# A change to a kernel

A Trainium2 kernel in Tile. Each change is traced through the code before it is run; then its result is given, and at the end why.

## The inputs

From the reference program:

~~~python
D_MODEL = 2048
BATCH = 1
SEQ = 1024
DEPTH = 1
PLE_DIM = 256
D_MIX = D_MODEL
D_GLA = D_MIX // 2
D_SB = D_MIX - D_GLA
GLA_HEADS = 4
GLA_DK = (D_GLA // 2) // GLA_HEADS
GLA_DV = D_GLA // GLA_HEADS
GLA_GATE_RANK = 16
GLA_TAU = 16.0
GLA_CHUNK = 64
SB_HEADS = 8
SB_DH = D_SB // SB_HEADS
SB_BLOCK = 128
EPS = 1e-6
GLA_QK = GLA_HEADS * GLA_DK
SPLITS = [GLA_QK, GLA_QK, D_GLA, D_GLA, GLA_GATE_RANK, D_SB, D_SB, D_SB, D_SB]
D_IN = sum(SPLITS)
kernel_name = "hybrid_gla_stickbreaking_parallel_heads"
_drawn_inputs = setup_inputs
def setup_inputs(seed: int = 0) -> dict:
    key = jax.random.key(seed)
    ks = jax.random.split(key, 12)
    f32 = jnp.float32
    x = jax.random.normal(ks[0], (BATCH, SEQ, D_MODEL), f32)
    p = jax.random.normal(ks[1], (DEPTH, BATCH, SEQ, PLE_DIM), f32)
    g_pre = 1.0 + 0.02 * jax.random.normal(ks[2], (DEPTH, D_MODEL), f32)
    w_in = jax.random.normal(ks[3], (DEPTH, D_MODEL, D_IN), f32) * D_MODEL ** -0.5
    w_a2 = jax.random.normal(ks[4], (DEPTH, GLA_GATE_RANK, GLA_QK), f32) * GLA_GATE_RANK ** -0.5
    b_a = 0.1 * jax.random.normal(ks[5], (DEPTH, GLA_QK), f32)
    g_gla_head = 1.0 + 0.02 * jax.random.normal(ks[6], (DEPTH, GLA_DV), f32)
    w_out = jax.random.normal(ks[7], (DEPTH, D_MIX, D_MODEL), f32) * D_MIX ** -0.5
    g_post = 1.0 + 0.02 * jax.random.normal(ks[8], (DEPTH, D_MODEL), f32)
    w_ple_gate = jax.random.normal(ks[9], (DEPTH, D_MODEL, D_MODEL), f32) * D_MODEL ** -0.5
    b_ple_gate = 0.02 * jax.random.normal(ks[10], (DEPTH, D_MODEL), f32)
    w_ple_proj = jax.random.normal(ks[11], (DEPTH, PLE_DIM, D_MODEL), f32) * PLE_DIM ** -0.5
    return {"x": x, "p": p, "g_pre": g_pre, "w_in": w_in, "w_a2": w_a2, "b_a": b_a,
            "g_gla_head": g_gla_head, "w_out": w_out, "g_post": g_post,
            "w_ple_gate": w_ple_gate, "b_ple_gate": b_ple_gate, "w_ple_proj": w_ple_proj}
def setup_inputs(seed=0):
    import zlib
    import numpy as np
    out = dict(_drawn_inputs(seed))
    spreads = {}
    factors = {}
    for name, (base, spread) in spreads.items():
        noise = np.random.default_rng([zlib.crc32(name.encode()), seed]).standard_normal(out[name].shape)
        drawn = base * np.exp(spread * noise) if base else spread * noise
        out[name] = __import__('jax').numpy.asarray(drawn.astype(out[name].dtype))
    for name, factor in factors.items():
        out[name] = (out[name] * factor).astype(out[name].dtype)
    return out
~~~

## The kernel

This version passes the check below. Parts that the changes do not touch are left out, as marked.

~~~python
from collections import deque
import functools
import heapq
import itertools
import numpy as np
import concourse.bass as bass
from concourse import mybir
from concourse._compat import with_exitstack
F32 = mybir.dt.float32
F32R = mybir.dt.float32r
U8 = mybir.dt.uint8
U16 = mybir.dt.uint16
AF = mybir.ActivationFunctionType
ALU = mybir.AluOpType
P = 128
D = 2048
T = 1024
HT = 512
KT = D // P
HALVES = (0, 1)
GLA_HEADS = 4
SB_HEADS = 8
DK = 128
TAU = 16.0
EPS = 1e-6
PLE = 256
LEVELS = (64, 32, 16, 8, 4, 2, 1)
OFF_GQ, OFF_GK, OFF_GV, OFF_GG, OFF_LR = 0, 512, 1024, 2048, 3072
OFF_SQ, OFF_SK, OFF_SV, OFF_SG = 3088, 4112, 5136, 6160
def unit_offsets():
    offs = []
    for h in range(GLA_HEADS):
        offs += [OFF_GK + P * h, OFF_GQ + P * h, OFF_GV + 2 * P * h, OFF_GV + 2 * P * h + P]
    for h in range(SB_HEADS):
        offs += [OFF_SK + P * h, OFF_SQ + P * h, OFF_SV + P * h]
    return offs
RATE_GLA = 1.0
W0, W1, W2 = 3, 6, 1
RATE_SB = 0.9
W3 = 10
V_MID, V_END, VW = ("X", "X"), ("E", "E"), 3
L1, L2, PERIOD = 8, 8, 5
W = 2 * HT
KP = KT // 2
LAG = 10
RATE_BG = 0.5
RATE_TAIL = 1.1
LAST_11 = 4
PACE_QKV, PACE_TAIL = 15, 4
@with_exitstack
def layer(ctx, tc, xT, w_in, w_gate, w_lr, w_a2, b_a, g_pre, g_head, w_out, g_post,
          w_g, b_g, w_p, pT, ident, masks, sel_in, out):
    nc = tc.nc
    V, A, G, PE = nc.vector, nc.scalar, nc.gpsimd, nc.tensor
    dma = nc.sync.dma_start
    dma2 = nc.sync.dma_start
    const = ctx.enter_context(tc.tile_pool(name="const", bufs=1))
    def gap(pool, n):
        pool.tile([P, n // 4], F32, name=f"gap{len(gaps)}")
        gaps.append(n)
    gaps = []
    gap(const, 128)
    act = ctx.enter_context(tc.tile_pool(name="act", bufs=1))
    top = ctx.enter_context(tc.tile_pool(name="top", bufs=1, side="right"))
    gap(top, 224)
    w_open = tc.tile_pool(name="w", bufs=4, side="right")
    wpool = w_open.__enter__()
    dram = ctx.enter_context(tc.tile_pool(name="dram", bufs=1, space=bass.MemoryType.DRAM))
    psum = ctx.enter_context(tc.tile_pool(name="psum", bufs=1, space=bass.MemoryType.PSUM))
    serial = [0]
    def nm(base):
        serial[0] += 1
        return f"{base}_{serial[0]}"
    def ps(tag):
        bufs = {"dn": 4, "z": 2, "t": 1, "o": 1}[tag]
        return psum.tile([P, HT], F32, tag=tag, name=nm(tag), bufs=bufs)
    def load_const(ap, dt=F32):
        t = const.tile(list(ap.shape), dt, name=nm("c"))
        dma(t, ap)
        return t
    def mm(o, lhsT, rhs, start, stop):
        PE.matmul(o, lhsT, rhs, start=start, stop=stop)
    def f(t):
        return t.bitcast(F32)
    A.preload_act_table_set("natural_log_exp_and_others")
    gpre_s = load_const(g_pre)
    gap(const, 192)
    ones_r = const.tile([P, P], F32R, name="ones_r")
    def split(hi, lo, src, eng=None):
        A.activation(hi, src, AF.Copy)
        (eng or V).tensor_tensor(lo, src, f(hi), op=ALU.subtract)
    def raw_tile():
        return wpool.tile([P, HT], F32, tag="raw", name=nm("raw"), bufs=2)
    new_raw = [raw_tile]
    turn_raw = [0]
    lo_eng = [V]
    def wload(src):
        n = src.shape[-1]
        with tc.high_priority(offset=700):
            raw = new_raw[turn_raw[0] % len(new_raw)]()
            turn_raw[0] += 1
            hi = wpool.tile([P, HT], F32R, tag="hi", name=nm("hi"))
            lo = wpool.tile([P, HT], F32R, tag="lo", name=nm("lo"))
            dma(raw[:, :n], src)
            split(hi[:, :n], lo[:, :n], raw[:, :n], lo_eng[turn_raw[0] % len(lo_eng)])
        return hi, lo
    def act_wide(hf, kp):
        return (act.tile([P, W], F32R, tag=f"h{hf}_{kp}", name=nm("ah")),
                act.tile([P, W], F32R, tag=f"l{hf}_{kp}", name=nm("al")))
    def part(t, k):
        return t[:, (k % 2) * HT:(k % 2 + 1) * HT]
    def parts(pairs):
        return [tuple(part(t, i) for t in pair) for pair in pairs for i in range(2)]
    def dense(wsrc, acts, halves, evac):
        out_ps = {hf: ps("dn") for hf in halves}
        for q in range(KT // 4):
            hi, lo = wload(wsrc[q])
            for kk in range(4):
                k = 4 * q + kk
                sl = slice(kk * P, (kk + 1) * P)
                for hf in halves:
                    ah, al = acts[hf][k]
                    mm(out_ps[hf], hi[:, sl], ah, k == 0, False)
                    mm(out_ps[hf], lo[:, sl], ah, False, False)
                    mm(out_ps[hf], hi[:, sl], al, False, k == KT - 1)
                if k < KT - 1:
                    step()
        for hf in halves:
            with tc.high_priority(offset=300):
                evac(hf, out_ps[hf])
        step()
    urgent, jobs, beside = deque(), deque(), deque()
    rate = [0.0, 0.0]
    pace = [0, PACE_QKV]
    def advance(queue):
        while queue:
            if next(queue[0], None) is not None:
                return True
            queue.popleft()
        return False
    def step():
        advance(urgent)
        pace[0] += 1
        if pace[0] % pace[1] == 0:
            advance(beside)
        rate[0] += rate[1]
        while rate[0] >= 1.0:
            rate[0] -= 1.0
            advance(jobs)
    def column_sums(z, src, hi, lo):
        split(hi, lo, src)
        mm(z, ones_r, hi, True, False)
        mm(z, ones_r, lo, False, True)
    def rsqrt_mean(acc, n, dst, new):
        z = ps("z")
        column_sums(z, acc, new(F32R), new(F32R))
        a, y, t = new(), new(), new()
        V.tensor_scalar(a, z, 1.0 / n, EPS, op0=ALU.mult, op1=ALU.add)
        A.activation(y, a, AF.Ln)
        A.activation(y, y, AF.Exp, scale=-0.5)
        V.tensor_tensor(t, y, y, op=ALU.mult)
        V.tensor_tensor(t, t, a, op=ALU.mult)
        V.tensor_scalar(t, t, -0.5, 1.5, op0=ALU.mult, op1=ALU.add)
        V.tensor_tensor(dst, y, t, op=ALU.mult)
    def new_rstd(hf):
        return const.tile([P, HT], F32, tag=f"rstd{hf}", name=nm("rstd"))
    rstd = {}
    def U(n):
        return [w_in[n, q] for q in range(4)]
    x_act = {hf: [None] * KT for hf in HALVES}
    pair = {}
    acc = {}
    lr_ps = {0: ps("t"), 1: ps("o")}
    first = [{hf: ps("dn") for hf in HALVES} for _ in range(2)]
    with tc.tile_pool(name="start", bufs=1) as sp:
        ones = sp.tile([P, P], F32, name="ones")
        V.memset(ones, 1.0)
        V.tensor_copy(ones_r, ones)
        warm = ps("z")
        for _ in range(14):
            mm(warm[:, :P], ones, ones, True, True)
        lr_raw = sp.tile([P, KT, 16], F32, name="lr_raw")
        lr_w = sp.tile([P, KT, 32], F32, name="lr_w")
        dma(lr_raw, w_lr)
        G.memset(lr_w, 0.0)
        V.tensor_tensor(lr_w[:, :, :16], lr_raw,
                        gpre_s.rearrange("p (k o) -> p k o", o=1).to_broadcast([P, KT, 16]), op=ALU.mult)
        raws = {hf: [] for hf in HALVES}
        squares_left = deque()
        def square(hf, k, raw):
            if k == 0:
                acc[hf] = sp.tile([P, HT], F32, name=f"acc{hf}")
                A.activation(acc[hf], raw, AF.Square)
                return
            sq = sp.tile([P, HT], F32, tag=f"sq{hf}", name=nm("sq"), bufs=2)
            A.activation(sq, raw, AF.Square)
            (V if hf == 0 else G).tensor_tensor(acc[hf], sq, acc[hf], op=ALU.add)
        for q in range(4):
            w = [wload(w_in[n, q]) for n in range(2)]
            for kk in range(4):
                k = 4 * q + kk
                sl = slice(kk * P, (kk + 1) * P)
                for hf in HALVES:
                    raw = sp.tile([P, HT], F32, tag="xraw", name=nm("xraw"), bufs=20)
                    dma(raw, part(xT[hf, k // 2], k))
                    raws[hf].append(raw)
                    if k % 2 == 0:
                        pair[hf] = act_wide(hf, k // 2)
                    ah, al = (part(t, k) for t in pair[hf])
                    x_act[hf][k] = (ah, al)
                    A.activation(ah, raw, AF.Copy, scale=gpre_s[:, k:k + 1])
                    V.scalar_tensor_tensor(al, raw, gpre_s[:, k:k + 1], f(ah), op0=ALU.mult,
                                           op1=ALU.subtract)
                    squares_left.append((hf, k, raw))
                    if len(squares_left) > LAG:
                        square(*squares_left.popleft())
                    for n in range(2):
                        mm(first[n][hf], w[n][0][:, sl], ah, k == 0, False)
                        mm(first[n][hf], w[n][1][:, sl], ah, False, False)
                        mm(first[n][hf], w[n][0][:, sl], al, False, k == KT - 1)
                    if kk == 3:
                        for g in range(4):
                            PE.matmul(lr_ps[hf][32 * g:32 * g + 32], lr_w[:, 4 * q + g], raws[hf][4 * q + g],
                                      start=q == 0, stop=q == 3, tile_position=(0, 32 * g))
        idn, gpost_s, bg_s, ba_s, ghead_s = (load_const(a) for a in (ident, g_post, b_g, b_a, g_head))
        gap(const, 64)
        while squares_left:
            square(*squares_left.popleft())
        with tc.high_priority(offset=300):
            for hf in HALVES:
                rstd[hf] = new_rstd(hf)
                rsqrt_mean(acc[hf], D, rstd[hf],
                           lambda dt=F32: sp.tile([P, HT], dt, tag="rs", name=nm("rs"), bufs=5))
    o_d = [[dram.tile([P, W], F32, name=f"o_d{kp}_{hf}") for kp in range(KP)] for hf in HALVES]
    og_d = [[dram.tile([P, W], F32, name=f"og_d{n}_{hf}") for n in range(KP)] for hf in HALVES]
    keep = ctx.enter_context(tc.tile_pool(name="keep", bufs=1, reuse_waits="tile"))
    with tc.tile_pool(name="att", bufs=1, reuse_waits="tile") as ap:
        BUFS = {"u": 12, "E": 2, "X": 2, "s": 2, "q": 1, "v": 1, "b": 1, "st": 2, "o": 1, "eb": 4}
        GLA_BUFS = {"a2": 1, "a2h": 1, "a2c": 1, "lr": 1, "kt": 1, "o2": 1, "mask": 1}
        SB_BUFS = {"E2": 2, "s2": 2}
        own = [tc.tile_pool(name="gla", bufs=1, reuse_waits="tile")]
        own.append(own[0].__enter__())
        def to_sb():
            own[0].__exit__(None, None, None)
            own[0] = tc.tile_pool(name="sb", bufs=1, reuse_waits="tile")
            own[1] = own[0].__enter__()
        def at(tag, shape=(P, HT), dt=F32):
            pool, bufs = (ap, BUFS[tag]) if tag in BUFS else (own[1], {**GLA_BUFS, **SB_BUFS}[tag])
            return pool.tile(list(shape), dt, tag=tag, name=nm(tag), bufs=bufs)
        eb_gap = []
        lrT = at("lr", dt=F32R)
        mask_s = at("mask", (P, P + 640), U8)[:, :P + 512]
        sel = at("E")
        dma(sel[:, :P + 2], sel_in)
        sel_r = at("X", (P, P), F32R)
        V.tensor_copy(sel_r, sel[:, :P])
        pick = const.tile([P, 2], F32, name="pick")
        gap(const, 224)
        V.tensor_copy(pick, sel[:, P:P + 2])
        mask_f = at("E")
        dma(mask_f, masks)
        V.tensor_copy(mask_s[:, P:], mask_f)
        V.tensor_copy(mask_s[:, :P], idn)
        def evac_plain(dst, scale=None):
            def go(hf, p):
                dst[hf] = at("u")
                if scale is None:
                    V.tensor_tensor(dst[hf], p, rstd[hf], op=ALU.mult)
                else:
                    V.scalar_tensor_tensor(dst[hf], p, scale, rstd[hf], op0=ALU.mult, op1=ALU.mult)
            return go
        def evac_turned(dst, parts):
            def go(hf, p):
                vt = at("v")
                V.tensor_tensor(vt, p, rstd[hf], op=ALU.mult)
                if parts == 1:
                    dst[hf] = at("u")
                else:
                    dst[hf] = (at("u", dt=F32R), at("u", dt=F32R))
                urgent.append(turn(vt, dst[hf], parts))
            return go
        def turn_by_dma(src, n, mid, tag):
            pl = at(mid, (P, 2 * n), U16)
            A.activation(pl.rearrange("p (two n) -> p two n", two=2),
                         src.bitcast(U16)[:, :2 * n].rearrange("p (n two) -> p two n", two=2), AF.Copy)
            tt = at(tag, (P, 2 * n), U16)
            nc.sync.dma_start(tt.rearrange("p (c t) -> p c t", t=P), pl, transpose=True)
            return tt.rearrange("p (two c t) -> p two c t", two=2, t=P)
        def turn(vt, dst, parts):
            w = turn_by_dma(vt, HT, V_MID[parts - 1], V_END[parts - 1])
            for _ in range(VW):
                yield 1
            full = dst if parts == 1 else at("o")
            V.tensor_copy(full.bitcast(U16).rearrange("p (c t two) -> p two c t", c=4, two=2), w)
            if parts == 2:
                split(*dst, full)
            yield 1
        def ch(t, c):
            return t[:, c * P:(c + 1) * P]
        def gla(h, kp, qp, vp):
            while urgent:
                yield 1
            a2, a2h, a2c = at("a2", (P, P)), at("a2h", (P, P), F32R), at("a2c", (P, P), F32R)
            dma2(a2, w_a2[:, h * P:(h + 1) * P])
            split(a2h, a2, a2)
            V.tensor_scalar(a2, a2, pick[:, 1:2], None, op0=ALU.mult)
            V.scalar_tensor_tensor(a2c, f(a2h), pick[:, 0:1], a2, op0=ALU.mult, op1=ALU.add)
            S = None
            for hf in HALVES:
                rows = slice(64 * hf, 64 * hf + 64)
                k, q = kp[hf], qp[hf]
                lg = ps("z")
                mm(lg, a2c[rows], lrT[rows], True, True)
                bias = ba_s[:, h:h + 1]
                b = at("b")
                V.tensor_scalar(b, lg, bias, 0.0, op0=ALU.add, op1=ALU.min)
                e = at("E")
                A.activation(e, lg, AF.Abs, bias=bias)
                A.activation(e, e, AF.Exp, scale=-1.0)
                A.activation(e, e, AF.Ln, bias=1.0)
                V.tensor_tensor(b, b, e, op=ALU.subtract)
                for c in range(4):
                    V.tensor_tensor_scan(ch(b, c), ch(b, c), ch(b, c), initial=0.0,
                                         op0=ALU.add, op1=ALU.bypass)
                sc = at("s")
                G.memset(sc, 0.0)
                qe = at("q")
                A.activation(qe, b, AF.Exp, scale=1.0 / TAU)
                b3 = b.rearrange("p (c t) -> p c t", c=4)
                if not eb_gap:
                    eb_gap.append(gap(ap, 128))
                eb = at("eb", (P, 4))
                V.tensor_copy(eb, qe[:, P - 1::P])
# ... lines 334 to 341 left out
                def cut(t, hl):
                    r = t.rearrange("p (n two h) -> p n two h", two=2, h=hl)
                    return r[:, :, 0, :], r[:, :, 1, :]
                def factors(hl):
                    n = HT // (2 * hl)
                    b_lo, b_hi = cut(b, hl)
                    ref = b_lo[:, :, hl - 1:hl].to_broadcast([P, n, hl])
# ... lines 349 to 358 left out
                def upper(t, hl):
                    r = t.rearrange("p (c n two h) -> p c n two h", c=4, two=2, h=hl)
                    return r[:, :, :, 1, :]
                def mask(i, hl):
                    n = 64 // hl
                    m = mask_s[:, P + i * 64:P + (i + 1) * 64].rearrange("p (o n h) -> p o n h", o=1, h=hl)
                    return m.to_broadcast([P, 4, n, hl])
                def level(li, x):
                    hl = LEVELS[li]
                    z = ps("z")
                    n = P - hl
                    for c in range(4):
                        mm(z[:n, c * 64:(c + 1) * 64].rearrange("p (n h) -> p n h", h=hl), ch(x, c)[:, :n],
                           cut(ch(x, c), hl)[1], True, True)
                    V.copy_predicated(upper(sc[:n], hl), mask(li, hl)[:n],
                                      z[:n, :256].rearrange("p (c n h) -> p c n h", c=4, h=hl))
                def sums(src):
                    n = src.shape[-1]
                    hi, lo = at("X", dt=F32R), at("E", dt=F32R)
                    split(hi[:, :n], lo[:, :n], src)
                    return hi[:, :n], lo[:, :n]
                def add_up(hi, lo):
                    n = hi.shape[-1]
                    z = ps("z")
                    mm(z[:, :n], ones_r, hi, True, False)
                    mm(z[:, :n], ones_r, lo, False, True)
                    return z
                def prep_diag():
                    e = at("E")
                    V.tensor_tensor(e, k, q, op=ALU.mult)
                    return sums(e)
                def put_diag(x):
                    c4 = "p (c t) -> p c t"
                    V.copy_predicated(sc.rearrange(c4, c=4),
                                      mask_s[:, :P].rearrange(c4, c=1).to_broadcast([P, 4, P]),
                                      add_up(*x).rearrange(c4, c=4))
                def prep_one():
                    e = at("E", (P, 256))
                    b_lo, b_hi = (v[:, :, 0] for v in cut(b, 1))
                    V.tensor_tensor(e, b_hi, b_lo, op=ALU.subtract)
                    A.activation(e, e, AF.Exp, scale=1.0 / TAU)
                    V.tensor_tensor(e, e, cut(k, 1)[0][:, :, 0], op=ALU.mult)
                    V.tensor_tensor(e, e, cut(q, 1)[1][:, :, 0], op=ALU.mult)
                    return sums(e)
                def put_one(x):
                    z = add_up(*x)[:, :256].rearrange("p (c n h) -> p c n h", c=4, h=1)
                    V.copy_predicated(upper(sc, 1), mask(6, 1), z)
                def prep_two():
                    x_lo, x_hi = cut(factors(2), 2)
                    e = at("E")
                    e3 = e.rearrange("p (s n h) -> p s n h", s=2, h=2)
                    V.tensor_tensor(e3[:, 0], x_lo, x_hi, op=ALU.mult)
                    V.tensor_tensor(e3[:, 1], x_lo[:, :, ::-1], x_hi, op=ALU.mult)
                    return sums(e)
                def put_two(x):
                    z = add_up(*x).rearrange("p (s c n h) -> p s c n h", s=2, c=4, h=2)
                    V.copy_predicated(upper(sc, 2), mask(5, 2), z[:, 0])
                    V.copy_predicated(upper(sc, 2), mask(7, 2), z[:, 1])
# ... lines 417 to 428 left out
                for i in range(len(terms)):
                    if i + 1 < len(terms):
                        xs.append(terms[i + 1][0]())
                    for _ in range(W2 if i < 4 else 1):
                        yield 1
                    terms[i][1](xs[i])
                    yield 1
                ot = (at("o"), at("o2"))
                for pr in range(2):
                    op = ps("o").rearrange("p (v t) -> p v t", v=2)
                    for c in (2 * pr, 2 * pr + 1):
# ... lines 440 to 444 left out
                        if not (hf == 1 and c == 3):
# ... lines 446 to 449 left out
                            if S is None:
                                A.activation(S1, ds[:, :256], AF.Copy)
                            else:
                                V.scalar_tensor_tensor(S1, S, eb[:, c:c + 1], ds[:, :256],
                                                       op0=ALU.mult, op1=ALU.add)
                            S = S1
# ... lines 456 to 466 left out
                tags = iter("XEXEX")
                rsqrt_mean(sq, 256, r, lambda dt=F32: at(next(tags), dt=dt))
                for dv in range(2):
                    V.scalar_tensor_tensor(ot[dv], ot[dv], ghead_s[:, dv:dv + 1], r,
                                           op0=ALU.mult, op1=ALU.mult)
                    dma2(part(o_d[hf][h], dv), ot[dv])
        def sb():
# ... lines 474 to 476 left out
            def pause(n):
                for _ in range(n):
                    tick[0] += 1
                    while later and later[0][0] <= tick[0]:
                        heapq.heappop(later)[2]()
                    yield 1
            def at_tick(t, fn):
                heapq.heappush(later, (tick[0] + t, len(order), fn))
                order.append(0)
            order = []
            items = [(hf, pr, c0) for hf in HALVES for pr in range(2)
                     for c0 in range(HT * hf, -1, -HT)]
            for h in range(SB_HEADS):
                while h not in sb_ready or (h == 0 and urgent):
                    yield from pause(1)
                kp, qp, vp = sb_ready.pop(h)
                if h == 0:
                    to_sb()
                kh, kl, qs, carry, accum = {}, {}, {}, {}, {}
                for hf, tag in ((0, "b"), (1, "q")):
                    kh[hf] = at(tag, dt=F32R)
                    kl[hf] = at("u", dt=F32R)
                    split(kh[hf], kl[hf], kp[hf])
                    yield from pause(1)
                def query(hf, qi):
                    if (hf, qi) not in qs and qi < 4:
                        t = at("st", (P, 256), F32R)
                        split(t[:, :P], t[:, P:], ch(qp[hf], qi))
                        qs[hf, qi] = t
                    return qs.get((hf, qi))
                def scores(hf, qi, c0):
                    S = (4 * hf + qi + 1) * P
                    n = min(S, c0 + HT) - c0
                    z = ps("z")
                    t, kf = query(hf, qi), c0 // HT
                    mm(z[:, :n], t[:, :P], kh[kf][:, :n], True, False)
                    mm(z[:, :n], t[:, :P], kl[kf][:, :n], False, False)
                    mm(z[:, :n], t[:, P:], kh[kf][:, :n], False, True)
                    query(hf, qi + 1)
                    kq = at("X", (P, HT + 64))[:, :HT + 1]
                    tag = "E2" if qi % 2 else "E"
                    sg = at(tag)
                    A.activation(kq[:, :n], z[:, :n], AF.Sigmoid, scale=-scale)
                    A.activation(sg[:, :n], z[:, :n], AF.Sigmoid, scale=scale)
                    if c0 == HT * hf:
                        G.memset(kq[:, n:n + 1], 1.0)
                        for t, fill in ((kq, 1.0), (sg, 0.0)):
                            G.affine_select(out=t[:, n - P:n], in_=t[:, n - P:n],
                                            pattern=[[-1, P]], compare_op=ALU.is_gt,
                                            fill=fill, base=0, channel_multiplier=1)
                    else:
                        V.tensor_copy(kq[:, n:n + 1], carry[qi])
                    rev = kq[:, 0:n][:, ::-1]
                    V.tensor_tensor_scan(rev, rev, rev, initial=kq[:, n:n + 1],
                                         op0=ALU.mult, op1=ALU.bypass)
                    if c0 > 0:
                        carry[qi] = at("eb", (P, 4))[:, 0:1]
                        V.tensor_copy(carry[qi], kq[:, 0:1])
                    V.tensor_tensor(sg[:, :n], sg[:, :n], kq[:, 1:n + 1], op=ALU.mult)
                    return turn_by_dma(sg, n, "X", tag), n
                def turned(out, g, parts):
                    wt = at("v")
                    to = wt.bitcast(U16).rearrange("p (i j t two) -> p two i j t", i=2, j=2, two=2)
                    n = 0
                    for j, (w, wn) in enumerate(parts):
                        m = min(2, wn // P - 2 * g)
                        if m > 0:
                            V.tensor_copy(to[:, :, :m, j], w[:, :, 2 * g:2 * g + m])
                            n = max(n, 256 * (m - 1) + P * (j + 1))
                    wh, wl = at("s", dt=F32R), at("s2", dt=F32R)
                    split(wh[:, :n], wl[:, :n], wt[:, :n])
                    out.extend((wh, wl, n))
                def values(h, vp, accum, item, g, last, w):
                    hf, pr, c0 = item
                    if hf not in accum:
                        accum[hf] = ps("ot"[hf])
                    op, (wh, wl, n) = accum[hf], w
                    for i in range(2):
                        m = min(256, n - 256 * i)
                        reg = op[:, pr * 256:pr * 256 + m]
                        c = 2 * g + i
                        vh, vl = (ch(x, c) for x in vp[c0 // HT])
                        wi = slice(256 * i, 256 * i + m)
                        begin = c0 == HT * hf and c == 0
                        mm(reg, vh, wh[:, wi], begin, False)
                        mm(reg, vl, wh[:, wi], False, False)
                        mm(reg, vh, wl[:, wi], False, last and i == 1)
                    if last and pr == 1:
                        ot = at("o")
                        o4 = ot.rearrange("p (a j t) -> p a j t", a=2, j=2)
                        a4 = op.rearrange("p (a j t) -> p a j t", a=2, j=2)
                        for j in range(2):
                            A.activation(o4[:, :, j], a4[:, :, 1 - j], AF.Copy)
                        dma2(part(o_d[hf][4 + h // 2], h), ot)
                for item in items:
                    hf, pr, c0 = item
                    rows = [scores(hf, 2 * pr, c0)]
                    yield from pause(1)
                    rows.insert(0, scores(hf, 2 * pr + 1, c0))
                    groups = rows[0][1] // 256
                    for g in range(groups):
                        w = []
                        at_tick(L1 + 2 * g, functools.partial(turned, w, g, rows))
                        at_tick(L1 + L2 + 2 * g, functools.partial(
                            values, h, vp, accum, item, g, c0 == 0 and g == groups - 1, w))
                    yield from pause(PERIOD)
            while later:
                yield from pause(1)
        sb_ready = {}
        def low_rank(hf):
            rows, rest = slice(64 * hf, 64 * hf + 64), slice(64 * hf + 32, 64 * hf + 64)
            t, hi, lo = at("v"), at("s", dt=F32R), at("s", dt=F32R)
            V.tensor_tensor(t, lr_ps[hf], rstd[hf], op=ALU.mult)
            split(hi, lo, t)
            for _ in range(W3):
                yield 1
            z = ps("z")
            mm(z, sel_r, hi, True, False)
            mm(z, sel_r, lo, False, True)
            A.activation(lrT[rows], z[rows], AF.Copy)
            V.tensor_tensor(lrT[rest], z[rest], f(lrT[rest]), op=ALU.subtract)
        sx_d = {n: [dram.tile([P, W], F32, name=f"{n}x_d{i}") for i in range(4)] for n in ("S1", "S2", "S3", "S4")}
        def x_sums():
            def x_part(hf, k):
                t = at("u")
                dma2(t, part(xT[hf, k // 2], k))
                return t
            def keep(name, k, t):
                dma2(part(sx_d[name][k // 2], k), t)
            for k in range(8):
                g, g8 = gpre_s[:, k:k + 1], gpre_s[:, k + 8:k + 9]
                s1, a21 = x_part(1, k + 8), x_part(1, k)
                A.activation(s1, s1, AF.Copy, scale=g8)
                V.scalar_tensor_tensor(s1, a21, g, s1, op0=ALU.mult, op1=ALU.add)
                keep("S1", k, s1)
                yield 1
                a11 = x_part(0, k)
                A.activation(a11, a11, AF.Copy, scale=g)
                V.scalar_tensor_tensor(a21, a21, g, a11, op0=ALU.mult, op1=ALU.subtract)
                keep("S3", k, a21)
                yield 1
                V.tensor_tensor(a11, a11, s1, op=ALU.subtract)
                keep("S2", k, a11)
                yield 1
                a12 = x_part(0, k + 8)
                V.scalar_tensor_tensor(a12, a12, g8, a11, op0=ALU.mult, op1=ALU.add)
                keep("S4", k, a12)
                yield 1
        rate[1] = RATE_GLA
        heads = [[{}, {}, {}, {}] for _ in range(GLA_HEADS)] + [[{}, {}, {}] for _ in range(SB_HEADS)]
        flat = [(h, i) for h, g in enumerate(heads) for i in range(len(g))]
        for u, (h, i) in enumerate(flat):
            dst = heads[h][i]
            if i == 1 and h < GLA_HEADS:
                ev = evac_plain(dst, float(DK) ** -0.5)
            elif i >= 2:
                ev = evac_turned(dst, 1 if h < GLA_HEADS else 2)
            else:
                ev = evac_plain(dst)
            if u == 5:
                beside.append(x_sums())
            if u < 2:
                for hf in HALVES:
                    with tc.high_priority(offset=1500):
                        dst[hf] = at("u")
                        A.activation(dst[hf], first[u][hf], AF.Copy, scale=1.0 if u == 0 else float(DK) ** -0.5)
                for hf in HALVES:
                    with tc.high_priority(offset=600):
                        V.tensor_tensor(dst[hf], dst[hf], rstd[hf], op=ALU.mult)
                if u == 1:
                    urgent.extend(low_rank(hf) for hf in HALVES)
            else:
                dense(U(u), x_act, HALVES, ev)
            if i == len(heads[h]) - 1:
                if h < GLA_HEADS:
                    jobs.append(gla(h, heads[h][0], heads[h][1], heads[h][2:]))
                else:
                    sb_ready[h - GLA_HEADS] = heads[h]
                    if h == GLA_HEADS:
                        jobs.append(sb())
                    rate[1] = RATE_SB if h > GLA_HEADS else rate[1]
        u1_d = dram.tile([P, W], F32, name="u1_d")
        c11_d = [dram.tile([P, W], F32, name=f"c11_d{i}") for i in range(4)]
        g_sets = {"S1": [], "S2": []}
        def x_set(name, hf):
            for k in range(8):
                t = at("u")
                dma2(t, part(sx_d[name][k // 2], k))
                yield 1
                if k % 2 == 0:
                    wides = act_wide(hf, k // 2)
                pair = tuple(part(x, k) for x in wides)
                split(*pair, t)
                g_sets[name].append(pair)
        def small_product(a, src, evac):
            p = ps("dn")
            for q in range(2):
                hi, lo = wload(part(src, q))
                for kk in range(4):
                    k = 4 * q + kk
                    sl = slice(kk * P, (kk + 1) * P)
                    ah, al = a[k]
                    mm(p, hi[:, sl], ah, k == 0, False)
                    mm(p, lo[:, sl], ah, False, False)
                    mm(p, hi[:, sl], al, False, k == 7)
                    if k % 2:
                        step()
            with tc.high_priority(offset=300):
                evac(p)
        u1_s = {}
        def keep_u1(j):
            def go(p):
                if j < 6:
                    if j % 2 == 0:
                        u1_s[j // 2] = keep.tile([P, W], F32, tag="ar", name=nm("ar"), bufs=3)
                    A.activation(part(u1_s[j // 2], j), p, AF.Copy)
                    return
                u1_s[j] = at("u")
                A.activation(u1_s[j], p, AF.Copy)
                dma2(part(u1_d, j), u1_s[j])
            return go
        def keep_11(j, new):
            def go(p):
                t = new()
                V.tensor_tensor(t, p, part(u1_s[j // 2], j) if j < 6 else u1_s[j], op=ALU.add)
                dma2(part(c11_d[j // 2], j), t)
            return go
        while beside:
            advance(beside)
        rate[1], pace[1] = RATE_TAIL, PACE_TAIL
        beside.append(x_set("S2", 1))
        for j in range(8):
            small_product(x_act[0][:8], w_gate[0, 0, j], keep_u1(j))
        while beside:
            advance(beside)
        beside.append(x_set("S1", 0))
        order_11 = (6, 7, 0, 1, 2, 3, 4, 5)
        for j in order_11[:8 - LAST_11]:
            small_product(x_act[0][8:], w_gate[1, 0, j], keep_11(j, lambda: at("u")))
        while urgent or jobs or beside:
            advance(beside)
            advance(urgent) or advance(jobs)
        own[0].__exit__(None, None, None)
    mp = ctx.enter_context(tc.tile_pool(name="mix", bufs=1, reuse_waits="tile"))
    late = [None]
    def mt(tag, bufs, n=W, dt=F32, name=None):
        pool = keep if tag == "ar" else mp if tag in ("wr", "wh", "wl", "cw") else late[0]
        return pool.tile([P, n], dt, tag=tag, name=nm(name or tag), bufs=bufs)
    cw = {}
    def at_cw(j):
        if j % 2 == 0:
            cw[0] = mt("cw", 1)
        return part(cw[0], j)
    for j in order_11[8 - LAST_11:]:
        small_product(x_act[0][8:], w_gate[1, 0, j], keep_11(j, lambda: at_cw(j)))
    w_open.__exit__(None, None, None)
    late[0] = ctx.enter_context(tc.tile_pool(name="late", bufs=1, reuse_waits="tile", side="right"))
    if True:
        slots = [[(1, kp) for kp in range(4, 8)], [(1, kp) for kp in range(4)], [(0, kp) for kp in range(4)]]
        def drams(name, n):
            return [dram.tile([P, W], F32, name=f"{name}{i}") for i in range(n)]
        def state(which):
            return [act.tile([P, W], F32, tag=f"{which}0_{kp}", name=nm("st")) for kp in range(4, 8)]
        def to_slot(s, i, raw):
            pair = act_wide(*slots[s][i])
            split(*pair, raw)
            return pair
        spare = itertools.cycle((("ar", 3), ("ar", 3), ("ar", 3), ("cw", 1)))
        def staged(src):
            t = mt(*next(spare))
            dma2(t, src)
            return t
        def job(gen):
            jobs.append(gen)
        def drain():
            while jobs:
                advance(jobs)
        def add(dst, a, b):
            V.tensor_tensor(dst, a, b, op=ALU.add)
        def sub(dst, a, b):
            V.tensor_tensor(dst, a, b, op=ALU.subtract)
        def wload2(src):
            raw = mt("wr", 4)
            dma(raw, src)
            return raw
        def wsplit(raw):
            hi, lo = mt("wh", 3, dt=F32R), mt("wl", 3, dt=F32R)
            split(hi, lo, raw)
            return hi, lo
        ahead = functools.partial(tc.high_priority, offset=700)
        soon = functools.partial(tc.high_priority, offset=300)
        def product(a, w, mid=None, at=4):
            p = ps("dn")
# ... lines 770 to 781 left out
        def u(j):
            return part(st_u[j // 2], j)
        def v(j):
            return part(st_v[j // 2], j)
        sets = {}
        def fill(name, slot, make):
            pairs = []
            for i in range(4):
                raw = make(i)
                yield 1
                pairs.append(to_slot(slot, i, raw))
                yield 1
            sets[name], sets[name + " pairs"] = parts(pairs), pairs
        def plain(src):
            return lambda i: staged(src[i])
        def both(a, b, op):
            def make(i):
                x, y = staged(a[i]), staged(b[i])
                op(x, x, y)
                return x
            return make
# ... lines 803 to 818 left out
        m_d, s2_d, t2_d, t3_d = drams("m_d", 4), drams("s2_d", 4), drams("t2_d", 8), drams("t3_d", 8)
        c_d = [drams(f"c{hf}_d", KP) for hf in HALVES]
        h_d = [drams(f"h{hf}_d", KP) for hf in HALVES]
        squared = {}
        def squares(hf, c):
            if hf not in squared:
                squared[hf] = mt("acc", 1)
                A.activation(squared[hf], c, AF.Square)
                return
            sq = mt("sq", 1)
            A.activation(sq, c, AF.Square)
            add(squared[hf], sq, squared[hf])
        r = {}
        def norm(hf):
            with tc.high_priority(offset=600):
                r[hf] = new_rstd(hf)
                s0, s1 = part(squared[hf], 0), part(squared[hf], 1)
                add(s0, s0, s1)
                hl = mt("sq", 1, dt=F32R)
                z = ps("z")
                column_sums(z, s0, part(hl, 0), part(hl, 1))
# ... lines 840 to 847 left out
        def stream(hf, kp, c):
            x = staged(xT[hf, kp])
            for n in (2 * kp, 2 * kp + 1):
                V.scalar_tensor_tensor(part(c, n), part(c, n), gpost_s[:, n:n + 1], r[hf],
                                       op0=ALU.mult, op1=ALU.mult)
            add(c, c, x)
            dma2(h_d[hf][kp], c)
            yield 1
        wide = {}
        def gate(n, hf, p, other):
            key = n // 8, hf
            if n % 2 == 0:
                wide[key] = mt("ev", 4)
            z = wide[key]
            with soon():
                add(part(z, n), p, other)
            if n % 2 == 0:
                return
            finish(z, hf, n // 2)
        def finish(z, hf, kp):
            o, g = staged(o_d[hf][kp]), mt("sq", 1)
            z3 = z.rearrange("p (a t) -> p a t", a=2)
            V.tensor_tensor(z3, z3, rstd[hf].rearrange("p (o t) -> p o t", o=1).to_broadcast([P, 2, HT]),
                            op=ALU.mult)
            A.activation(g, z, AF.Silu)
            V.tensor_tensor(z, g, o, op=ALU.mult)
            dma2(og_d[hf][kp], z)
        def gates_11():
            for i in range(4):
                finish(staged(c11_d[i]), 0, i)
                yield 1
        t2_d, t3_d = drams("g2_d", 8), drams("g3_d", 8)
        dma2(st_u[3], u1_d)
        for j in range(8):
# ... lines 882 to 890 left out
            with soon():
                add(u(j), p, part(u1_s[j // 2], j) if j < 6 else u(j))
            p = product(g_sets["S1"], w1)
            with soon():
                add(v(j), p, u(j))
        drain()
        job(fill("S3", 1, plain(sx_d["S3"])))
        job(fill("S4", 2, plain(sx_d["S4"])))
        job(gates_11())
        for j in range(8):
            with ahead():
# ... lines 902 to 914 left out
        drain()
        job(fill("A11", 0, plain(og_d[0])))
        for j in range(8):
            with ahead():
# ... lines 919 to 922 left out
        st_u, st_v = state("h"), state("l")
        job(sums_12())
        for j in range(8):
            with ahead():
# ... lines 927 to 932 left out
        drain()
        job(fill("S3", 0, both(og_d[1], og_d[0], sub)))
        for j in range(8):
            with ahead():
# ... lines 937 to 949 left out
        drain()
        job(fill("A22", 1, plain(og_d[1][4:])))
        job(fill("A12", 2, plain(og_d[0][4:])))
        for j in range(8):
            with ahead():
# ... lines 955 to 964 left out
        drain()
        job(fill("S4", 0, both(og_d[0][4:], s2_d, add)))
        for j in range(8):
            with ahead():
# ... lines 969 to 977 left out
        def stream_1(half, slot):
            pairs = []
            for i in range(4):
                c = staged(c_d[1][4 + i]) if half else st_u[i]
                yield from stream(1, 4 * half + i, c)
                pairs.append(to_slot(slot, i, c))
                yield 1
            sets[half] = parts(pairs)
        norm(1)
        job(stream_1(0, 1))
        for j in range(8):
            with ahead():
# ... lines 990 to 998 left out
        drain()
        job(stream_1(1, 2))
        for j in range(8):
            with ahead():
# ... lines 1003 to 1010 left out
        def load_p(hf):
            raw = staged(pT[hf])
            hi, lo = mt("sq", 1, dt=F32R, name="ph"), mt("acc", 1, dt=F32R, name="pl")
            split(hi, lo, raw)
            p_act[hf] = parts([(hi, lo)])
        def embed(n, hf):
            def go():
                if hf not in p_act:
                    load_p(hf)
                wr, wh, wl = mt("pr", 1, 256), mt("ph", 1, 256, F32R), mt("pl", 1, 256, F32R)
                with tc.high_priority(offset=400):
                    dma2(wr, w_p[n])
                    split(wh, wl, wr)
                z = ps(next(pw_tags))
                for k in range(2):
                    sl = slice(k * P, (k + 1) * P)
# ... lines 1027 to 1032 left out
        def gated(n, hf, p, other, last=False):
# ... lines 1034 to 1038 left out
            add(t, p, other)
            g = mt("g", 1, HT)
            A.activation(g, t, AF.Sigmoid, bias=bg_s[:, n:n + 1])
            V.tensor_tensor(t, pw.pop((n, hf)), g, op=ALU.mult)
# ... lines 1043 to 1048 left out
        def stream_0():
# ... lines 1050 to 1062 left out
            sets["S2"], sets["pairs2"] = parts(s2), s2
        job(stream_0())
        for j in range(8):
            with ahead():
# ... lines 1067 to 1070 left out
        drain()
        job(fill("S1", 1, lambda i: st_v[i]))
        for j in range(8):
            with ahead():
# ... lines 1075 to 1079 left out
        def make_4(i):
            a = staged(h_d[1][4 + i])
            for t in sets["pairs2"][i]:
                add(a, a, f(t))
            return a
        t2_d = drams("u2_d", 8)
        st_v = state("l")
        job(fill("S4", 2, make_4))
        for j in range(8):
            with ahead():
# ... lines 1090 to 1100 left out
        drain()
        job(fill("S3", 0, both(h_d[0], h_d[1], sub)))
        job(fill("A22", 1, plain(h_d[0][4:])))
        for j in range(8):
            with ahead():
# ... lines 1106 to 1110 left out
        for j in range(8):
            with ahead():
# ... lines 1113 to 1115 left out
                w3, w4 = wsplit(t3), wsplit(t4)
            p = product(sets["S3"], w3, embed(8 + j, 0), at=6 if j == 0 else 4)
            with soon():
                gated(8 + j, 0, p, v(j))
# ... lines 1120 to 1123 left out
def units(w):
    n = w.shape[1] // P
    w = w.reshape(4, 4, P, n, P)
    return np.ascontiguousarray(w.transpose(3, 0, 2, 1, 4)).reshape(n, 4, P, 4 * P)
def quarters(w):
    w = w.reshape(2, 8, P, 2, 8, P)
    return np.ascontiguousarray(w.transpose(0, 3, 4, 2, 1, 5)).reshape(2, 2, 8, P, 8 * P)
def columns(v):
    return np.ascontiguousarray(v.reshape(-1, P).T)
def kernel(x, p, g_pre, w_in, w_a2, b_a, g_gla_head, w_out, g_post, w_ple_gate, b_ple_gate,
# ... lines 1134 to 1137 left out
    def c(a):
        return np.ascontiguousarray(np.asarray(a))
    def tokens(a):
        k = a.shape[1] // P
        return c(a.T.reshape(k // 2, 2, P, 2, HT).transpose(3, 0, 2, 1, 4)).reshape(2, k // 2, P, W)
    w = np.asarray(w_in)[0]
    wi = np.concatenate([w[:, o:o + P] for o in unit_offsets()], axis=1)
    a2 = np.asarray(w_a2)[0]
    a2 = np.concatenate([a2] * 8, axis=0)
# ... lines 1147 to 1177 left out
    args = {n: nc.dram_tensor(n, a.shape, mybir.dt.from_np(a.dtype), kind="ExternalInput").ap()
            for n, a in ins.items()}
    out = nc.dram_tensor("out", (2, KP, P, W), F32, kind="ExternalOutput").ap()
# ... lines 1181 to 1183 left out
    o = np.asarray(r.results[0]["out"])
    o = o.reshape(2, KP, P, 2, HT)
    return np.ascontiguousarray(o.transpose(0, 4, 1, 3, 2)).reshape(1, T, D)
~~~

## The check

Each version is built for the chip and then run in the instruction-level simulator with its race detector on. The run must end, and the outputs must be finite and agree with the reference within bounds. A version can fail by a data race, a semaphore race, a deadlock, NaN or inf, wrong values, a read of memory that it has not written, or a refusal by the build. The simulator fills memory that was never written with NaN and refuses most reads of bytes that still belong to an earlier tile. Tile gives a tile its slot at its first write; tiles of one tag take their slots in the order in which the code first writes them, while other ready work may be reordered; a deadlock over slots is found when the kernel is built. The race detector takes semaphore waits and drains, with what follows from them, as order. Queue order serves between TensorE's matmuls and transposes, except in the row-tile case below; on another engine it does not order a compute instruction's write after an earlier compute instruction's read, whatever the distance. It also counts as data races, when nothing orders them, two engines on one PSUM bank and 32-partition quadrant, reads included; two matmuls from different row tiles of one tiling mode into one bank and quadrant; and two Pool instructions in which different Q7 cores both read or both write the same 16 partitions, the cores being counted from each operand's start partition. A wait on an engine's compute instruction covers its earlier compute instructions. Most reads of SBUF or PSUM bytes last written under another tensor's name are refused, padding included.

## Change 1, to the kernel above

~~~diff
--- before.py
+++ after.py
@@ -37,7 +37,7 @@
 RATE_GLA = 1.0
 W0, W1, W2 = 3, 6, 1
 RATE_SB = 0.9
-W3 = 10
+W3 = 4
 V_MID, V_END, VW = ("X", "X"), ("E", "E"), 3
 L1, L2, PERIOD = 8, 8, 5
 W = 2 * HT
@@ -189,7 +189,7 @@
         squares_left = deque()
         def square(hf, k, raw):
             if k == 0:
-                acc[hf] = sp.tile([P, HT], F32, name=f"acc{hf}")
+                acc[hf] = new_rstd(hf)
                 A.activation(acc[hf], raw, AF.Square)
                 return
             sq = sp.tile([P, HT], F32, tag=f"sq{hf}", name=nm("sq"), bufs=2)
@@ -226,11 +226,6 @@
         gap(const, 64)
         while squares_left:
             square(*squares_left.popleft())
-        with tc.high_priority(offset=300):
-            for hf in HALVES:
-                rstd[hf] = new_rstd(hf)
-                rsqrt_mean(acc[hf], D, rstd[hf],
-                           lambda dt=F32: sp.tile([P, HT], dt, tag="rs", name=nm("rs"), bufs=5))
     o_d = [[dram.tile([P, W], F32, name=f"o_d{kp}_{hf}") for kp in range(KP)] for hf in HALVES]
     og_d = [[dram.tile([P, W], F32, name=f"og_d{n}_{hf}") for n in range(KP)] for hf in HALVES]
     keep = ctx.enter_context(tc.tile_pool(name="keep", bufs=1, reuse_waits="tile"))
@@ -583,6 +578,15 @@
             while later:
                 yield from pause(1)
         sb_ready = {}
+        def norm_first(hf):
+            for _ in range(4 if hf == 0 else 2):
+                yield 1
+            tags = iter("ssEEv")
+            rsqrt_mean(acc[hf], D, acc[hf], lambda dt=F32: at(next(tags), dt=dt))
+            rstd[hf] = acc[hf]
+            for i in range(2):
+                t = heads[0][i][hf]
+                V.tensor_tensor(t, t, rstd[hf], op=ALU.mult)
         def low_rank(hf):
             rows, rest = slice(64 * hf, 64 * hf + 64), slice(64 * hf + 32, 64 * hf + 64)
             t, hi, lo = at("v"), at("s", dt=F32R), at("s", dt=F32R)
@@ -640,11 +644,8 @@
                     with tc.high_priority(offset=1500):
                         dst[hf] = at("u")
                         A.activation(dst[hf], first[u][hf], AF.Copy, scale=1.0 if u == 0 else float(DK) ** -0.5)
-                for hf in HALVES:
-                    with tc.high_priority(offset=600):
-                        V.tensor_tensor(dst[hf], dst[hf], rstd[hf], op=ALU.mult)
                 if u == 1:
-                    urgent.extend(low_rank(hf) for hf in HALVES)
+                    urgent.extend(job(hf) for job in (norm_first, low_rank) for hf in HALVES)
             else:
                 dense(U(u), x_act, HALVES, ev)
             if i == len(heads[h]) - 1:
~~~

### Trace

1. The hunks, in diff order.
 - `W3` goes from 10 to 4: fewer yields in `low_rank`.
 - `acc[hf]` becomes `new_rstd(hf)`: const pool, tag `rstd{hf}`, [128, 512] F32, in place of a tile of pool `start`.
 - The block computing `rstd` inside `start` is deleted, with its five-slot tag `rs`.
 - `norm_first(hf)` is added: a generator calling `rsqrt_mean` on tags s, s, E, E, v and one `z` bank, with the result written over `acc[hf]`, then two multiplies on `heads[0][0..1][hf]`.
 - The multiplies for u < 2 are deleted, and `urgent` receives norm_first(0), norm_first(1), low_rank(0), low_rank(1).

2. Does every use of `rstd[hf]` in Python come after its assignment? The dict stays empty until `norm_first` reaches `rstd[hf] = acc[hf]`. The first evacuation is that of u=2 through `dense`, where `evac` runs after the k loop. That loop calls `step()` for k = 0..14, which is 15 steps, and each calls `advance(urgent)` once.
 - Steps 1 to 4: norm_first(0) yields.
 - Step 5: norm_first(0) runs its body and ends; `advance` pops it and takes norm_first(1)'s first yield.
 - Step 6: second yield of norm_first(1).
 - Step 7: norm_first(1) runs its body and ends; low_rank(0) starts, reads `rstd[0]`, and yields.
 - Steps 8 to 10: yields 2 to 4 of low_rank(0).
 - Step 11: low_rank(0) ends and low_rank(1) starts, reading `rstd[1]`.
 - Steps 12 to 14: its remaining yields. Step 15: it ends and the queue is empty.
 So both entries exist from step 7, and the evacuation after step 15 finds them. No unit below 2 evacuates through `dense`, and `first` is copied without rstd. `jobs` and `beside` are empty during u=2: the first job is appended after u=3, `x_sums` at u=5.

3. Name binding. `norm_first` uses `heads`, assigned after the `def` but before any generator is advanced. `job` in the generator expression is local to that expression and does not touch the later `def job(gen)`. `extend` consumes the expression at once; its outer loop is over functions, so the order is norm, norm, low, low.

4. Are the four tiles of heads[0][0] and heads[0][1] scaled exactly once? At u=0 and u=1, `A.activation(dst[hf], first[u][hf], AF.Copy, ...)` fills them in full with the scale factor. `norm_first(hf)` multiplies `heads[0][0][hf]` and `heads[0][1][hf]`, once per half. Their first reader is `gla(0, ...)`, queued after u=3, whose first lines yield while `urgent` is non-empty. The product is the same (copy, then rstd), traced later than before and ahead of every reader.

5. Who writes `acc[hf]` and when? At k=0, ScalarE writes all 512 columns by `AF.Square`; for k = 1..15 VectorE (hf 0) or Pool (hf 1) adds `sq`. LAG is 10, and the loop `while squares_left` still drains the rest inside `start`, so all 16 squares are traced before any `step()`. The consumer `column_sums` reads acc on ScalarE (`hi`) and VectorE (`lo`). Tile tracks these same-tile dependencies across engines.

6. Aliasing: `rsqrt_mean(acc[hf], D, acc[hf], ...)`. The source is read only inside `column_sums`, by `split`; z, a, y and t carry everything later. The last line `V.tensor_tensor(dst, y, t, op=ALU.mult)` overwrites acc. Its order after the ScalarE read also follows by data: hi, to z, to a, to y. The VectorE read in `lo` reaches z likewise. The overwrite takes nothing away.

7. Lifetime of the tag `rstd{hf}`. Its first tile is now first written at k=0 of the start loop, inside pool const, which outlives `start`. The next tile of that tag is `r[hf] = new_rstd(hf)` in the later `norm`; the number and sequence of tiles per tag is the same as before (one as rstd, one as r). Readers of the first tile added by this change sit at u=2, far ahead of the second. Parts of `norm` are left out, but its tile call is printed.

8. Slots of the five temporaries. Calls in `rsqrt_mean`: hi=s, lo=s, a=E, y=E, t=v; exactly five letters, so `next(tags)` does not run out.
 - s (2 slots): norm 0 fills both; norm 1 needs them after the matmuls on z; then low_rank(0) and low_rank(1) take two each. Nobody holds one s while waiting for a third.
 - E (2 slots): `sel` and `mask_f` came before. `sel` is freed by the copies to `sel_r` and `pick`, `mask_f` by the copy into `mask_s`. Neither has a reader at u=2 or later.
 - v (1 slot): norm 0, norm 1, low_rank(0), low_rank(1), then the evacuations of u=2; each is done by VectorE or ScalarE work that needs no later v.
 - X: `sel_r` still holds one until low_rank(1), before the first `turn`.
 Could this form a cycle? Each wait of `norm_first` and `low_rank` points to earlier-traced work, and first writes within a tag follow code order. None is found.

9. PSUM. `z` has two banks: `warm`, then norm 0, norm 1, low 0, low 1 in sequence, each read out by VectorE or ScalarE before its slot passes on. `dn` has four: u=2 needs two, freed by the ScalarE copies of `first`, which depend on no rstd. `lr_ps` keeps banks t and o until `low_rank`; their next takers are `gla` and `sb`, after `urgent` empties. The first matmul in `column_sums` has start=True over the full bank, so the Trainium skill's PSUM rule on clearing written-bits is met in each group.

10. Operands. ScalarE Copy into F32R, VectorE reading z as its only PSUM input, all starting at partition 0: legal. No Pool instruction is added, and Pool's adds on acc[1] keep start partition 0, so each core meets its own 16 partitions. Space shrinks: `start` loses two acc tiles and five rs tiles, const holds the same two, and att adds no tag.

11. Removed blocks. The deleted high-priority wrappers set scheduling preference only. `start` closes with fewer readers of its memory; `acc` no longer lies there, so att's reuse of the region cannot hit it.

12. Weighing. No fault was found on any schedule. The riskiest new access is the u=2 evacuation's read of `rstd[hf]`; it is closed by the 15 calls of `step()` under `if k < KT - 1`, with norm_first(1) done at step 7. The in-place write over acc is closed by the data chain in step 6. The forecast is that the version passes.

Verdict before the run: it passes the check (chance of passing: 92 in 100).

### Result

The version passed the check.

## Why change 1 passed

A near version deadlocked:

~~~text
DeadlockException: Deadlock detected!
Tile a2_613_3056 (needed by I-3059, InstDMACopy from kernel.py::299) is waiting for a slot of tag 'a2' of pool 'gla' (bufs=1); all of that tag's slots are held by a2_413_2087.
Tile a2c_415_2089 (needed by I-2094, InstTensorScalarPtr from kernel.py::302) is waiting for a slot of tag 'a2c' of pool 'gla' (bufs=1); all of that tag's slots are held by a2c_217_1127.
Tile X_156_780 (needed by I-784, InstTensorTensor from kernel.py::161) is waiting for a slot of tag 'X' of pool 'att' (bufs=2); all of that tag's slots are held by X_137_694, X_154_778.
[cut]
~~~

From that version to this one:

~~~diff
--- before.py
+++ after.py
@@ -582,5 +582,5 @@
             for _ in range(4 if hf == 0 else 2):
                 yield 1
-            tags = iter("XEXEX")
+            tags = iter("ssEEv")
             rsqrt_mean(acc[hf], D, acc[hf], lambda dt=F32: at(next(tags), dt=dt))
             rstd[hf] = acc[hf]
~~~

The easiest place to break is `tags = iter("ssEEv")`, which feeds `rsqrt_mean` in the order hi, lo, a, y, t. The last three overlap: `V.tensor_tensor(t, y, y, op=ALU.mult)` first writes t while a must survive for `V.tensor_tensor(t, t, a, op=ALU.mult)`. Here a and y take the two E slots and t the single v slot. hi and lo take the two s slots. X is not touched.

That matters because `sel_r = at("X", (P, P), F32R)` keeps one of the two X slots until the matmuls of `low_rank`, which come after both `norm_first` calls and whose operands depend on `rstd`.

The near version's "XEXEX" put hi, a and t on X. Only one X slot was free. hi gave it to a, and t then found none. The message shows this: X_156_780, needed by an InstTensorTensor, waits on X_137_694 (likely `sel_r`) and X_154_778 (likely a). a is released only by an instruction that reads t, and `sel_r` only by matmuls that need t's result. The a2 and a2c lines are likely later work stuck behind it.

The rule, a slot passes on only after its holder's last reader, is shown by the message and by the code's `bufs`. `gla` itself uses "XEXEX", safely, since it yields while `urgent` is non-empty and so `sel_r` is finished.

The trace in hindsight. A detail of step 9: it has every `z` tile, `warm` included, read out before its slot passes on, but no printed line reads `warm`, whose slot waits only for its matmuls. Step 8 decided it: it set the five temporaries against their slots and noted that `sel_r` holds an X until low_rank(1). It left two things unsaid: a, y and t are live together and need three slots, and the E check named only earlier tenants, not a and y side by side. Step 12 ranked the Python read of `rstd` as the main risk, whereas the near version's run places the danger in the slots. The recount of step 2 holds: 15 calls, norm_first(1) done at call 7, the queue empty at call 15. The pass settles, for the check, the in-place write over acc and the z-bank sequence that steps 6 and 9 argued. It settles nothing about the chip.

To carry over. When a helper with several temporaries is moved to draw on shared pool tags, count which temporaries are live together and which long-lived tile already holds a slot of each tag. A tile freed only by work that needs the helper's result leaves its slot unavailable.
